# A change to a kernel

A Trainium2 kernel in Tile. Each change is traced through the code before it is run; then its result is given, and at the end why.

## The inputs

From the reference program:

~~~python
D_MODEL = 1024
BATCH = 1
SEQ = 2048
DEPTH = 2
N_MIXERS = 2
N_GLA = (DEPTH + 1) // N_MIXERS
N_RWKV = DEPTH // N_MIXERS
GLA_HEADS = 4
GLA_KEY_WIDTH = D_MODEL // 2
GLA_VAL_WIDTH = D_MODEL
GLA_DK = GLA_KEY_WIDTH // GLA_HEADS
GLA_DV = GLA_VAL_WIDTH // GLA_HEADS
GLA_GATE_RANK = 16
GLA_GATE_NORMALIZER = 16.0
GLA_CHUNK = 64
GLA_IN = 2 * GLA_KEY_WIDTH + 2 * GLA_VAL_WIDTH + GLA_GATE_RANK
RWKV_HEAD = 64
RWKV_WIDTH = D_MODEL
RWKV_HEADS = RWKV_WIDTH // RWKV_HEAD
RWKV_DECAY_RANK = 64
RWKV_ICLR_RANK = 64
RWKV_IN = 4 * RWKV_WIDTH + RWKV_DECAY_RANK + RWKV_ICLR_RANK
RMS_EPS = 1e-6
GN_EPS = 64e-5
kernel_name = "hybrid_gla_rwkv7_interleaved"
_first_inputs = setup_inputs
_narrow_inputs = setup_inputs
~~~

The reference program's inputs, by name, type and shape:

~~~text
x: float32 [1, 2048, 1024]
gla_pre_norm: float32 [1, 1024]
gla_w_in: float32 [1, 1024, 3088]
gla_w_alpha_up: float32 [1, 16, 512]
gla_b_alpha: float32 [1, 512]
gla_head_norm: float32 [1, 256]
gla_w_out: float32 [1, 1024, 1024]
gla_post_norm: float32 [1, 1024]
rwkv_pre_norm: float32 [1, 1024]
rwkv_w_in: float32 [1, 1024, 4224]
rwkv_mu: float32 [1, 4224]
rwkv_w0: float32 [1, 1024]
rwkv_w_decay_up: float32 [1, 64, 1024]
rwkv_a0: float32 [1, 1024]
rwkv_w_iclr_up: float32 [1, 64, 1024]
rwkv_k_k: float32 [1, 1024]
rwkv_k_a: float32 [1, 1024]
rwkv_r_k: float32 [1, 16, 64]
rwkv_ln_w: float32 [1, 1024]
rwkv_ln_b: float32 [1, 1024]
rwkv_w_out: float32 [1, 1024, 1024]
rwkv_post_norm: float32 [1, 1024]
~~~

## The kernel

This version passes the check below. Parts that the changes do not touch are left out, as marked.

~~~python
import heapq
import math
from contextlib import ExitStack
from types import SimpleNamespace
import concourse.bass as bass
import concourse.tile as tile
from concourse import mybir
from concourse._compat import with_exitstack
F32 = mybir.dt.float32
F32R = mybir.dt.float32r
AF = mybir.ActivationFunctionType
ALU = mybir.AluOpType
PSUM = bass.MemoryType.PSUM
DRAM = bass.MemoryType.DRAM
P = 128
T = 2048
# ... lines 17 to 19 left out
NH = T // HALF
TB = 512
NTB = HALF // TB
C = 64
NC_ = TB // C
GH, GDK, GDV = 4, 128, 256
SC = 128
NS = TB // SC
# ... lines 28 to 32 left out
        "gla_post_norm", "rwkv_pre_norm", "rwkv_w_in", "rwkv_mu", "rwkv_w0", "rwkv_w_decay_up", "rwkv_a0",
        "rwkv_w_iclr_up", "rwkv_k_k", "rwkv_k_a", "rwkv_r_k", "rwkv_ln_w", "rwkv_ln_b", "rwkv_w_out",
        "rwkv_post_norm"]
_OUTS = [((1, T, D), "float32")]
def _places(*groups):
    res = {}
    for name, p in groups:
        res.update((f"{name}{j}", q) for j, q in enumerate(p)) if isinstance(p, tuple) else res.update({name: p})
    return res
class Trunk:
    def __init__(self, ctx, tc, ins, out):
        self.tc, self.nc, self.i, self.out = tc, tc.nc, ins, out
        self.sb = ctx.enter_context(tc.tile_pool(name="sb", bufs=1))
        self.pp = ctx.enter_context(tc.tile_pool(name="pp", bufs=1, space=PSUM))
        self.dr = ctx.enter_context(tc.tile_pool(name="dr", bufs=1, space=DRAM))
        self.n = 0
        self.last = {}
        self.clock, self.events = None, []
# ... lines 51 to 57 stand in the diff
        return self.sb.tile([P, *shape], dt, tag=tag, name=f"{tag}_{self.n}", bufs=self.BUFS[tag])
    def const(self, name, shape, dt=F32):
        return self.sb.tile(shape, dt, tag=name, name=name, bufs=1)
    def ps(self, tag, shape):
        self.n += 1
        return self.pp.tile(shape, F32, tag=tag, name=f"ps_{tag}_{self.n}", bufs=self.PB[tag])
    def put(self, name, fn, base=None):
        if self.clock is None:
            fn()
            return
        self.n += 1
        t = (self.clock if base is None else base) + self.PLACE[name]
        heapq.heappush(self.events, (t, self.n, fn))
    def run(self, until):
        while self.events and self.events[0][0] < until:
            self.clock, _, fn = heapq.heappop(self.events)
            fn()
        self.clock = until
    def mm(self, out, lhsT, rhs, start=True, stop=True):
        return self.nc.tensor.matmul(out, lhsT, rhs, start=start, stop=stop)
    def order(self, key, ins):
        prev = self.last.get(key)
        if prev is not None:
            self.tc.add_manual_dep(ins.ins, prev.ins.name,
                                   mybir.DependencyInfo(mybir.DependencyClass.NoSync, mybir.DependencyReason.DATA),
                                   reason="accumulation groups of one bank")
        self.last[key] = ins
    def mm3(self, out, lh, ll, rh, rl, nk, lsel, rsel, key=None, first=True, last=True):
        n = 3 * nk
        j = 0
        for k in range(nk):
            for a, b in ((lh, rh), (lh, rl), (ll, rh)):
                ins = self.mm(out, lsel(a, k), rsel(b, k), start=first and j == 0, stop=last and j == n - 1)
                if key is not None:
                    self.order(key, ins)
                j += 1
    def blocksum(self, out, hi, lo):
        self.mm(out, self.bo, hi, stop=False)
        self.mm(out, self.bo, lo, start=False)
    def split(self, src, hi, lo, quick=False):
        g = self.nc.gpsimd
        if not quick:
            g.tensor_scalar(hi, src, 1.0, 0.0, op0=ALU.mult, op1=ALU.add)
# ... lines 101 to 103 left out
        for c in (slice(0, n), slice(n, 2 * n)):
            self.nc.scalar.copy(hi[:, c], src[:, c])
            self.nc.vector.tensor_sub(lo[:, c], src[:, c], hi[:, c].bitcast(F32))
    def wfetch(self, src, a, b, quick=False, more=None, tags=("wh", "wl", None)):
# ... lines 108 to 111 left out
        st = self.t(tags[2] or ("ws", "Ti")[self.raws % 2], 1024)[:, :w]
        V = lambda t: t.rearrange("p (k c) -> p k c", k=a)
        nc.sync.dma_start(V(st)[:, :, 0:b], src.rearrange("(k p) c -> p k c", p=P))
        if more is not None:
            nc.sync.dma_start(V(st)[:, :, b:], more.rearrange("(k p) c -> p k c", p=P))
        def split():
            hi, lo = (self.t(t, 1024, dt=F32R)[:, :w] for t in tags[:2])
            if quick is not None:
                self.split(st, hi, lo, quick)
                return V(hi), V(lo)
            def part(c):
                c = slice(c * w // 3, (c + 1) * w // 3)
                nc.scalar.copy(hi[:, c], st[:, c])
                nc.gpsimd.tensor_sub(lo[:, c], st[:, c], hi[:, c].bitcast(F32))
            return V(hi), V(lo), [lambda c=c: part(c) for c in range(3)]
        return split
    def eighths(self, src, done, then):
# ... lines 129 to 131 left out
        def load(k):
            st = self.t("qs", TB)
            self.nc.sync.dma_start(st, src[k * P:(k + 1) * P, :])
            def high():
                self.nc.scalar.copy(hi[:, k, :], st)
                self.put("part.low", low)
            def low():
                self.nc.vector.tensor_sub(lo[:, k, :], st, hi[:, k, :].bitcast(F32))
                then()
            self.put("part.high", high)
        return [lambda k=k: load(k) for k in range(NK)]
    def setup(self, ahead=True):
        nc, i = self.nc, self.i
        g = nc.gpsimd
        if ahead:
            staged = [self.t("A", D) for _ in range(4)]
            gb = [self.t("bv", TB) for _ in range(2)]
# ... lines 149 to 153 left out
        ident = self.ident = self.const("ident", [P, P])
        g.memset(ident, 0.0)
        g.affine_select(out=ident, in_=ident, compare_op=ALU.not_equal, fill=1.0, base=0, pattern=[[-1, P]],
                        channel_multiplier=1)
        cc = self.cc = self.const("cc", [P, 6])
        for j, v in enumerate((1.0, 15 * math.log(2.0), GN_EPS, -0.5)):
            g.memset(cc[:, j:j + 1], v)
        self.one, self.c15, self.geps, self.nhalf = (cc[:, j:j + 1] for j in range(4))
# ... lines 162 to 165 left out
        self.ys = [[self.dr.tile([D, TB], F32, tag=f"ys_{l}_{q}", name=f"ys_{l}_{q}", bufs=1)
                    for q in range(NH * NTB)] for l in range(2)]
    def constants(self):
        nc, g, ident = self.nc, self.nc.gpsimd, self.ident
        mk = self.mask = self.const("mask", [P, P])
# ... lines 171 to 188 left out
        for h in (0, 64):
            g.tensor_scalar(cen[h:h + 64, h:h + 64], ident[h:h + 64, h:h + 64], 1.0, -1.0 / 64, op0=ALU.mult,
                            op1=ALU.add)
# ... lines 192 to 194 left out
        X = mybir.AxisListType.X
        nc.vector.tensor_reduce(m4q, ident.rearrange("p (q r c) -> p q r c", q=4, r=4), axis=X, op=ALU.add)
        nc.vector.tensor_reduce(m4, m4q.rearrange("p q r -> p r q"), axis=X, op=ALU.add)
        nc.vector.tensor_reduce(id32, ident.rearrange("p (q j) -> p j q", q=4), axis=X, op=ALU.add)
        m2 = self.m2 = self.const("m2", [P, 2])
        nc.vector.tensor_reduce(m2, m4.rearrange("p (u h) -> p u h", u=2), axis=X, op=ALU.add)
        mask16 = self.mask16 = self.const("mask16", [P, 32])
        g.memset(mask16[:, 16:32], 0.0)
        nc.vector.tensor_reduce(mask16[:, 0:1], id32[:, 16:32], axis=X, op=ALU.add)
        nc.vector.tensor_copy(mask16[:, 1:16], mask16[:, 0:1].broadcast_to([P, 15]))
# ... lines 205 to 207 left out
        self.Q = [self.t(t, GDV) for t in ("Tl", "TD", "TT", "wt")]
# ... lines 209 to 212 left out
    def params(self):
        nc, i = self.nc, self.i
        rows = self.t("L", 1024)
        vecs = [("mu", i["rwkv_mu"], 33), ("w0", i["rwkv_w0"], 8), ("a0", i["rwkv_a0"], 8), ("kk", i["rwkv_k_k"], 8),
                ("ka", i["rwkv_k_a"], 8), ("rk", i["rwkv_r_k"], 8), ("lw", i["rwkv_ln_w"], 8),
                ("lb", i["rwkv_ln_b"], 8), ("ba", i["gla_b_alpha"], 4), ("gh", i["gla_head_norm"], 2)]
        tot = sum(v[2] for v in vecs)
# ... lines 220 to 226 left out
        tp = self.ps("tp", [P, 512])
        nc.tensor.transpose(tp[:, 0:tot], rows[0:tot, 0:P], self.ident[0:tot, 0:tot])
        prm = self.const("prm", [P, tot])
        nc.vector.tensor_copy(prm, tp[:, 0:tot])
# ... lines 231 to 234 left out
        for dst, src, bias in (("omu", "mu", 1.0), ("nw0", "w0", 0.0), ("na0", "a0", 0.0), ("oka", "ka", 1.0)):
            nc.vector.tensor_scalar(self.v[dst], self.v[src], -1.0, bias, op0=ALU.mult, op1=ALU.add)
    def yrows(self, layer, half, j):
        q, c = divmod(8 * half + j, 4)
        return self.ys[layer][q][:, c * P:(c + 1) * P]
    def rstd(self, ss, n):
        nc = self.nc
        w = ss.shape[1]
        u = self.t("s1", 8)
        nc.vector.tensor_scalar(u[:, 0:w], ss, 1.0 / n, RMS_EPS, op0=ALU.mult, op1=ALU.add)
        r = self.t("s1", 8)
        nc.gpsimd.tensor_tensor(r[:, 0:w], u[:, 0:w], self.nhalf.broadcast_to([P, w]), op=ALU.pow)
        return r[:, 0:w]
    def norms(self, src, gb, done, staged=None):
# ... lines 249 to 253 left out
        if staged is None:
            pair = [self.t("A", D) for _ in range(2)]
        def square(j):
# ... lines 257 to 261 left out
            ss = self.t("s1", 8)
            ins = nc.scalar.activation(lo[:, :, j * P:(j + 1) * P], xt.rearrange("p (k c) -> p k c", k=NK), AF.Square,
                                       accum_out=ss[:, 0:1])
            if staged is None:
                self.order("start", ins)
            xts[j], rs[j] = xt, self.rstd(ss[:, 0:1], D)
        def scale(j):
            for kg in range(2):
                c2 = slice(kg * TB, (kg + 1) * TB)
                nc.vector.scalar_tensor_tensor(xts[j][:, c2], xts[j][:, c2], rs[j], gb[kg], op0=ALU.mult, op1=ALU.mult)
        def turn(j, kg):
            cols = slice(j * P, (j + 1) * P)
            tp = self.ps("tp", [P, 4, P])
            for k in range(4):
                nc.tensor.transpose(tp[:, k, :], xts[j][:, (kg * 4 + k) * P:(kg * 4 + k + 1) * P], self.ident)
            o = hi[:, kg * 4:kg * 4 + 4, cols]
            res = nc.scalar.copy(o, tp)
            nc.vector.tensor_sub(lo[:, kg * 4:kg * 4 + 4, cols], tp, o.bitcast(F32))
            return res
        return square, scale, turn
    def prenorm(self, src, gb, done):
        square, scale, turn = self.norms(src, gb, done)
        square(0)
        scale(0)
        for j in range(4):
            if j < 3:
                square(j + 1)
                scale(j + 1)
            for kg in range(2):
                yield self.PRE[0] + self.PRE[1] * (2 * j + kg)
                turn(j, kg)
    def acc(self, py, y, W):
        for k in range(NK):
            if k % 2 == 0:
                yield
            for m, (a, b) in enumerate(((0, 0), (0, 1), (1, 0))):
                self.mm(py, y[a][:, k, :], W[b][:, k, :], start=k == 0 and m == 0, stop=k == NK - 1 and m == 2)
    def outfirst(self, j, y, W):
        py = self.ps("pj", [P, TB])
        yield from self.acc(py, y, W)
        o = self.t(("kx", "rx")[j % 2], TB)
        self.nc.scalar.copy(o, py)
        self.nc.sync.dma_start(self.raw[j * P:(j + 1) * P, :], o)
    def outproj(self, take, W, g, res, dst, raw=None, g2=None, h2=None):
# ... lines 306 to 311 left out
        for ch, t in enumerate(gb2):
            nc.sync.dma_start(t, g2[0, c2(ch)].partition_broadcast(P))
        def finish(half, j, py, ss):
# ... lines 315 to 332 left out
            for ch in range(2):
                nc.vector.scalar_tensor_tensor(hs[ch], xt[ch], r, gb2[ch], op0=ALU.mult, op1=ALU.mult)
                tp = self.ps("ch", [P, 4, P])
# ... lines 336 to 344 left out
        for grp in groups:
            py = {}
# ... lines 347 to 362 left out
    def layer1out(self, x):
# ... lines 364 to 366 left out
        for ch in range(2):
            rh = self.t("R", NK, TB, dt=F32R)
            rl = self.t("R", NK, TB, dt=F32R)
            for k in range(NK):
                st = self.t(("kx", "rx")[k % 2], TB)
# ... lines 372 to 389 left out
        for _ in proj:
# ... lines 391 to 402 left out
        a(o, o, AF.Exp, scale=-1.0)
# ... lines 404 to 455 left out
    def load_alpha(self, h):
        us = self.t("us", 2, P)
        for r in (0, 16, 32):
            self.nc.sync.dma_start(us[r:r + 16, 0, :], self.i["gla_w_alpha_up"][0, :, h * P:(h + 1) * P])
        up = self.uh[0:48, 0, :]
# ... lines 461 to 463 left out
    def start(self, proj, norms, load, fetched, loaded):
        square, scale, turn = norms
# ... lines 466 to 514 left out
    def gla_proj(self, u, half, h, nxt, tbs, hT, take, ads, res):
# ... lines 516 to 528 left out
        def face(tb):
            tp = self.ps("tp", [P, NS, SC])
# ... lines 531 to 536 left out
            pz = self.ps("tp", [P, TB])
# ... lines 538 to 572 left out
        for tb, o in zip(tbs, res):
            v = o[2] = self.t("A", NS, GDV)
            pv = [self.ps(t, [P, w]) for t in ("ch", "ch", "pj", "pj")]
# ... lines 576 to 597 left out
        for which in self.feats(h, (2, 3, 4, 5)):
            W = take()
            for tb, o in zip(tbs, res):
# ... lines 601 to 607 left out
                else:
                    if u % 2 == 0:
                        if b == 0:
                            sg = self.t("ra", 2, TB)
# ... lines 612 to 617 left out
    def gla_rec(self, half, h, tb, span, q, k, v, sg, f):
        nc = self.nc
        at = lambda p: span[0] + span[1] * p
        Q = self.Q[h]
        yield at(self.REC[0])
        pt = self.ps("tp", [P, NS, SC])
# ... lines 624 to 635 left out
        pa = self.ps("tp", [P, NS, SC])
# ... lines 637 to 645 left out
        def pair(tag, x):
            t = self.t(tag, 2, GDV, dt=F32R)
            nc.scalar.copy(t[:, 0], x)
            (nc.vector if tag == "wa" else nc.gpsimd).tensor_sub(t[:, 1], x, t[:, 0].bitcast(F32))
            return t[:, 0], t[:, 1]
        def three(out, a, b, start, stop, key=None):
            for j, (x, y) in enumerate(((0, 0), (0, 1), (1, 0))):
                ins = self.mm(out, a[x], b[y], start=start and j == 0, stop=stop and j == 2)
                if key is not None:
                    self.order(key, ins)
        Qb = self.t("BK", 2, GDV)
        Qf = self.t("y", 2, GDV)
        Qn = Qb[:, 1, :]
        nc.gpsimd.tensor_scalar(Qn, Q, f[:, 4:5], 0.0, op0=ALU.mult, op1=ALU.add)
        og = [self.t("BK", 2, GDV) for _ in range(2)]
        ss = self.t("s1", 8)
        po = None
        Qhl, vhl = pair("wa", Qn), pair("qs", v[:, 0, :])
        for n in range(NS):
            yield at(self.REC[2] + self.REC[3] * n)
            if n % 2 == 0:
                po = self.ps(("y", "x")[n // 2], [P, 2, GDV])
            key = po.tensor.name
            pS = self.ps("tp", [P, GDV])
            three(pS, (kh[:, n, :], kl[:, n, :]), vhl, True, True)
            ab = [((atth[:, n, :], attl[:, n, :]), vhl), ((qh[:, n, :], ql[:, n, :]), Qhl)]
            for j, (a, b) in enumerate(reversed(ab) if n == 0 else ab):
                three(po[:, n % 2, :], a, b, j == 0, j == 1, key)
            if n < NS - 1:
                vhl = pair(("S", "qs")[n % 2], v[:, n + 1, :])
            nc.gpsimd.tensor_scalar(Qf[:, n % 2, :], Qn, f[:, n:n + 1], 0.0, op0=ALU.mult, op1=ALU.add)
            Qn = Q if n == NS - 1 else Qb[:, n % 2, :]
            nc.vector.scalar_tensor_tensor(Qn, pS, f[:, n:n + 1], Qf[:, n % 2, :], op0=ALU.mult, op1=ALU.add)
# ... lines 679 to 687 left out
        for b in range(2):
            yield at(self.REC[4] + self.REC[5] * b)
            pt = self.ps("tp", [P, NS, SC])
            for n in range(NS):
                nc.tensor.transpose(pt[:, n, :], og[n // 2][:, n % 2, b * P:(b + 1) * P], self.ident)
            oT = self.t(("sq", "BK")[b], TB)
            nc.vector.scalar_tensor_tensor(oT, pt.rearrange("p a b -> p (a b)"), self.v["gh"][:, b:b + 1], sg[b],
# ... lines 695 to 697 left out
    def shifted(self, name, pp, blk, o, then):
# ... lines 699 to 701 left out
        def last():
            nc.vector.scalar_tensor_tensor(o, pp, self.v["omu"][:, blk:blk + 1], ts[:, 0:TB], op0=ALU.mult, op1=ALU.add)
            if then is not None:
                then()
            self.put(name + ".carry", lambda: nc.gpsimd.tensor_scalar(cr, ts[:, TB:TB + 1], 1.0, 0.0, op0=ALU.mult,
                                                                      op1=ALU.add))
        def previous():
            nc.scalar.activation(ts[:, 1:TB + 1], pp, AF.Copy, scale=self.v["mu"][:, blk:blk + 1])
            self.put(name + ".sum", last)
        nc.gpsimd.tensor_scalar(ts[:, 0:1], cr, 1.0, 0.0, op0=ALU.mult, op1=ALU.add)
        self.put(name + ".mu", previous)
    def projw(self, name, hT, W, blk, o, then=None):
        pp = self.ps("pj", [P, TB])
        for k in range(NK):
            if k % 2 == 0:
                yield
            for m, (a, b) in enumerate(((0, 0), (0, 1), (1, 0))):
                self.mm(pp, W[a][:, k, :], hT[b][:, k, :], start=k == 0 and m == 0, stop=k == NK - 1 and m == 2)
        self.shifted(name, pp, blk, o, then)
    def lowrank(self, o, res):
        nc = self.nc
        H = (slice(0, 64), slice(64, 128))
        z = o[0:64, :]
        def tanh1():
            nc.scalar.activation(z, z, AF.Exp, scale=-2.0)
            self.put("tanh2", tanh2)
        def tanh2():
            nc.vector.tensor_scalar(z, z, 1.0, None, op0=ALU.add)
# ... lines 730 to 733 left out
        def tanh4():
            nc.vector.tensor_scalar(z, z, 2.0, -1.0, op0=ALU.mult, op1=ALU.add)
            self.put("high", high)
        def high():
            res.extend(self.t(t, TB, dt=F32R) for t in ("xw", "xa"))
            for h, x in zip(H, res):
                nc.scalar.copy(x[h], o[h])
            self.put("low", low)
        def low():
            for h, x in zip(H, res):
                nc.vector.tensor_sub(o[h], o[h], x[h].bitcast(F32))
            self.put("swap", swap)
        def swap():
            ps = self.ps("tp", [P, TB])
            for h in range(2):
                self.mm(ps[H[1 - h]], self.ident[H[h], H[h]], o[H[h]])
            self.put("face", lambda: face(ps))
        def face(ps):
            nc.scalar.copy(res[0][H[1]], ps[H[1]])
            nc.vector.tensor_copy(res[1][H[0]], ps[H[0]])
        self.put("tanh1", tanh1)
    def load_up(self, hp):
        i = self.i
        us = self.up = self.t("us", 2, P)
        for b, w in enumerate((i["rwkv_w_decay_up"], i["rwkv_w_iclr_up"])):
            for h in (0, 64):
                self.nc.sync.dma_start(us[h:h + 64, b, :], w[0, :, hp * P:(hp + 1) * P])
    def split_up(self, j):
        g, us = self.nc.gpsimd, self.up
        if j == 0:
            g.tensor_scalar(self.uh, us, 1.0, 0.0, op0=ALU.mult, op1=ALU.add)
            return
        for b in range(2):
            q = slice(64 * b, 64 * b + 64)
# ... lines 768 to 770 left out
    EARLY = 2
    SPAN = (0.6, 1, 1)
    END = (12, 12, 12, 12)
    def rwkv(self, g, out):
        nc, i = self.nc, self.i
        w, wo = i["rwkv_w_in"][0], i["rwkv_w_out"][0]
        off = dict(kx=8, rx=0, vx=16, sg=24, wa=32)
        steps = [(half, hp, tb) for half in range(NH) for tb in range(NTB) for hp in range(NHP)]
        N = len(steps)
        hT, W, tiles, parts = [], [], {}, []
        keys, blocks = [], []
        for n in range(-1, N + 1):
            m = n + 1
            if m < N:
                keys += [("wa", m)] * (m % NHP == 0) + [("kx", m), ("rx", m), ("vx", m)]
            if n >= N - 1:
                keys += [("out", j) for j in ((0, 1), (2, 3))[n - N + 1]]
            sg = n if n < self.EARLY else n - 1
            keys += [("sg", sg)] * (n >= 0 and (n == 0 or sg >= self.EARLY or n < self.EARLY))
# ... lines 790 to 798 left out
        def fetch():
            nxt.raw = None
            if blocks:
                src, a, b, quick = (*blocks.pop(0), False)[:4]
                st = self.t("ws", 1024)
                nc.sync.dma_start(st.rearrange("p (k c) -> p k c", k=a), src.rearrange("(k p) c -> p k c", p=P))
                nxt.raw = st, quick
        def split(name):
            if nxt.raw is None:
                return
            st, quick = nxt.raw
            pair = []
            ready.append(pair)
            def high():
                hi, lo = (self.t(t, 1024, dt=F32R) for t in ("wh", "wl"))
                pair.extend(x.rearrange("p (k c) -> p k c", k=NK) for x in (hi, lo))
                if quick:
                    self.split(st, hi, lo, True)
                    fetch()
                else:
                    nc.gpsimd.tensor_scalar(hi, st, 1.0, 0.0, op0=ALU.mult, op1=ALU.add)
                    self.put(name + ".low", lambda: low(hi, lo))
            def low(hi, lo):
                nc.gpsimd.tensor_sub(lo, st, hi.bitcast(F32))
                fetch()
            if quick:
                high()
            else:
                self.put(name + ".high", high)
        def more():
            if parts and len(blocks) < 25:
                self.put("part", parts.pop(0))
        def take(name="out"):
            split(name)
            if parts and len(blocks) >= 25 and len(blocks) % self.EVERY == 0:
                self.put("part", parts.pop(0))
            return ready.pop(0)
        def stream():
            for name, m in keys:
# ... lines 838 to 840 left out
                half, hp, tb = steps[m]
                blk = off[name] + (hp if name != "wa" else 0)
# ... lines 843 to 848 left out
                if name == "sg" and (m == 0 or hp == NHP - 1):
# ... lines 850 to 852 left out
                    else:
                        ch = q - NH * NTB
                        parts.extend(self.eighths(wo[:, ch * TB:(ch + 1) * TB], W, more))
# ... lines 856 to 859 left out
        for m, t in enumerate(self.first):
            k = slice(2 * m, 2 * m + 2)
            nc.scalar.copy(hi[:, k, :], t)
            (nc.gpsimd if m == 3 else nc.vector).tensor_sub(lo[:, k, :], t, hi[:, k, :].bitcast(F32))
        self.S = self.t("S", NHP, C)
        nc.gpsimd.memset(self.S, 0.0)
        self.ul = self.t("ul", 2, P, dt=F32R)
        for b in range(2):
            q = slice(64 - 64 * b, 128 - 64 * b)
            nc.gpsimd.tensor_scalar(self.ul[q, b, :], self.ident[q, :], 0.0, 0.0, op0=ALU.mult, op1=ALU.add)
        self.Ti = self.t("Ti", NC_, 2 * C)
        nc.gpsimd.memset(self.Ti, 0.0)
# ... lines 872 to 878 left out
        for _ in range(4 * 4 + 1):
            next(filler)
        self.clock = 0.0
        with self.tc.manual_schedule(engines={mybir.EngineType.PE, mybir.EngineType.DVE, mybir.EngineType.Activation,
                                              mybir.EngineType.Pool}):
            for n in range(N + 3):
                cnt = (12 if n == self.EARLY else 16) + self.MORE[n % NHP] * (n < N - NHP) if n + 1 < N else self.END[n + 1 - N]
                names = [f"f{c}" for c in range(16) if cnt > 12 or c % 4 != 3] + [f"e{c}" for c in range(cnt - 16)]
                for f in names:
                    self.put(f, lambda: next(filler, None), n)
                if n < N:
                    half, hp, tb = steps[n]
                    nx = steps[n + 1][1] if n + 1 < N else None, steps[n + 2][1] if n + 2 < N else None
                    self.step(n, half, hp, tb, tiles["x", n - hp], nx, tiles)
                self.run(n + 1)
            self.run(N + 9)
        self.clock = None
# ... lines 896 to 911 stand in the diff
        ("inv_t", 1.4268), ("inv_tt", 1.5042), ("inv_tt2", 1.7010), ("k_mul", 0.3125), ("k_rate", 0.2612),
# ... lines 913 to 938 stand in the diff
    PRE = 0.2, 0.1
    def merge(self, *gens):
        act = [[next(g, None), j, g] for j, g in enumerate(gens)]
        while True:
            act = [a for a in act if a[0] is not None]
            if not act:
                return
            a = min(act, key=lambda a: (int(a[0] * self.SLOTS + 1e-6), a[1]))
            a[0] = next(a[2], None)
    def step(self, n, half, hp, tb, wa, nx, tiles):
        nc = self.nc
        act, dve, pool = nc.scalar, nc.vector, nc.gpsimd
        col = lambda name: self.v[name][:, hp:hp + 1]
        V3 = lambda a: a.rearrange("p (c t) -> p c t", c=NC_)
        f1 = lambda a: a.rearrange("p c t -> p (c t)")
        H = (slice(0, 64), slice(64, 128))
        hf = [slice(j * NC_ // 2, (j + 1) * NC_ // 2) for j in range(2)]
        put = lambda name, fn: self.put(name, fn, n)
        T = SimpleNamespace()
        def piece(fn):
            put(fn.__name__, fn)
        def pieces(count):
            return lambda fn: [put(f"{fn.__name__}{j}", lambda j=j: fn(j)) for j in range(count)]
        @piece
        def zero():
            T.s = self.t("s", NC_, C + 1)
            pool.memset(T.s[:, :, 0:1], 0.0)
            T.s1 = T.s[:, :, 1:C + 1]
        @piece
        def pw():
            T.pw = self.ps("tp", [P, TB])
            for u in (self.uh, self.ul):
                self.mm(T.pw, u[:, 0, :], wa[0], start=u is self.uh, stop=u is self.ul)
        @piece
        def s_exp():
            act.activation(T.s1, V3(T.pw), AF.Exp, scale=-1.0, bias=col("nw0"))
        @piece
        def s_ln():
            act.activation(T.s1, T.s1, AF.Ln, bias=self.one)
        @piece
        def s_inv():
            act.activation(T.s1, T.s1, AF.Exp, scale=-1.0)
        @piece
        def scan():
            T.ep = self.t("ce", NC_, C + 1)
            dve.tensor_tensor_scan(f1(T.ep), self.m520, f1(T.s), 0.0, op0=ALU.mult, op1=ALU.add)
        @piece
        def e_minus():
            T.em = V3(f1(T.s)[:, 0:TB])
            act.activation(T.em, T.ep[:, :, 1:C + 1], AF.Exp, scale=KAPPA)
        @piece
        def e_plus():
            act.activation(f1(T.ep), f1(T.ep), AF.Exp, scale=-KAPPA)
        @piece
        def ends():
            T.pc = self.t("cs", 8)
            pool.tensor_scalar(T.pc, T.ep[:, :, C], 1.0, 0.0, op0=ALU.mult, op1=ALU.add)
        @piece
        def pa():
            T.pa = self.ps("tp", [P, TB])
            for u in (self.uh, self.ul):
                self.mm(T.pa, u[:, 1, :], wa[1], start=u is self.uh, stop=u is self.ul)
# ... lines 1001 to 1006 left out
        def a_exp():
            T.a = self.t("a", TB)
            act.activation(T.a, T.pa, AF.Exp, scale=-1.0, bias=col("na0"))
        @piece
        def a_ln():
            act.activation(T.a, T.a, AF.Ln, bias=self.one)
        @piece
        def a_inv():
            act.activation(T.a, T.a, AF.Exp, scale=-1.0)
        @pieces(2)
        def ae(j):
            if j == 0:
                T.ae = [self.t(t, NC_ // 2, C) for t in ("TD", "TT")]
            pool.tensor_tensor(T.ae[j], V3(T.a)[:, hf[j]], T.em[:, hf[j]], op=ALU.mult)
        @piece
        def k_rate():
            pool.tensor_scalar(T.a, T.a, col("ka"), col("oka"), op0=ALU.mult, op1=ALU.add)
# ... lines 1024 to 1028 left out
        def kk():
            T.kk = self.t("kkx", TB)
            pool.tensor_scalar(T.kk, tiles["kx", n], col("kk"), 0.0, op0=ALU.mult, op1=ALU.add)
# ... lines 1032 to 1043 left out
        def pn():
            T.pn = self.ps("tp", [P, TB])
            self.blocksum(T.pn, T.hl[:, 0, :], T.hl[:, 1, :])
        @piece
        def n_ln():
            act.activation(T.sq, T.pn, AF.Ln, scale=2.0 ** 30)
        @piece
        def n_exp():
            act.activation(T.sq, T.sq, AF.Exp, scale=-0.5, bias=self.c15)
# ... lines 1053 to 1056 left out
        def bk_k():
            T.bk = self.t("bk", NC_, 3 * C)
            dve.tensor_mul(T.bk[:, :, C:2 * C], V3(T.k), T.em)
        @piece
        def ra_a():
            T.ra = self.t("ra", NC_, 2 * C)
            dve.tensor_mul(T.ra[:, :, 0:C], V3(T.kk), T.ep[:, :, 0:C])
        @pieces(2)
        def bk_b(j):
            dve.scalar_tensor_tensor(T.bk[:, hf[j], 0:C], V3(T.kk)[:, hf[j]], -1.0, T.ae[j], op0=ALU.mult, op1=ALU.mult)
        @piece
        def bk_copy():
            act.copy(T.bk[64:128, :, 2 * C:], T.bk[64:128, :, 0:C])
            T.lh = T.bk[H[0], :, 0:2 * C], T.bk[H[1], :, C:3 * C]
        @piece
        def ra_r():
            T.r = tiles["rx", n]
            pool.tensor_tensor(T.ra[:, :, C:], V3(T.r), T.ep[:, :, 1:C + 1], op=ALU.mult)
        @pieces(2)
        def pv(j):
            if j == 0:
                T.pv = self.ps("tp", [P, NC_ // 2, 2, C])
                T.v = tiles["vx", n]
            for j in (2 * j, 2 * j + 1):
                self.mm(T.pv[:, j], T.v[:, 2 * j * C:2 * (j + 1) * C], self.cen)
        @pieces(2)
        def ve(cg):
            if cg == 0:
                T.ve = [self.t("ve", 4, 2, C) for _ in range(2)]
            v = T.ve[cg]
            for e in range(2):
                for h in range(2):
                    act.copy(v[H[1 - h], e::2, h, :], T.pv[H[e], 2 * cg:2 * cg + 2, h, :])
# ... lines 1090 to 1092 left out
        @piece
        def r_high():
            T.rh = self.t("kkx", TB, dt=F32R)
            act.copy(T.rh, T.r)
        @piece
        def r_low():
            T.rl = self.t("s", TB, dt=F32R)
            dve.tensor_sub(T.rl, T.r, T.rh.bitcast(F32))
        @piece
        def pb():
            T.pb = self.ps("tp", [P, TB])
            self.blocksum(T.pb, T.rh, T.rl)
        @piece
        def bonus():
            T.bv = self.t("bv", TB)
            dve.tensor_mul(T.bv, T.pb, T.v)
        @pieces(4)
# ... lines 1110 to 1116 stand in the diff
                T.pA[cg] = [self.ps("tp", [P, 4, 2 * C]) for _ in range(2)]
            for c in (2 * j, 2 * j + 1):
                for h in range(2):
                    self.mm(T.pA[cg][h][:, c % 4, :], T.lh[h][:, c, :], T.ra[H[h], c, :])
# ... lines 1121 to 1127 stand in the diff
            if j == 0:
                T.AD = self.t("AD", 16, 2, NC_)
# ... lines 1130 to 1136 stand in the diff
                T.pB = [self.ps("tp", [P, NC_, C]) for _ in range(2)]
            for c in range(4 * j, 4 * j + 4):
                for h in range(2):
                    nc.tensor.transpose(T.pB[h][:, c, :], T.lh[h][:, c, :], self.ident[H[h], H[h]])
        @pieces(2)
        def tokens(h):
            if h == 0:
                T.BK = [self.t("BK", 4, 2, C) for _ in range(2)]
            for cg in range(2):
                act.copy(T.BK[cg][:, :, h, :], T.pB[h][:, cg * 4:cg * 4 + 4, :])
        @piece
        def lanes():
            L = self.t("L", 1024)
            T.L = L[:, 0:512].rearrange("p (t s) -> p t s", t=16)
            T.M = L[:, 512:768].rearrange("p (t s) -> p t s", t=16)
            T.E = L[:, 768:1024].rearrange("p (i m) -> p i m", i=32)
            dve.transpose(T.L, T.AD.rearrange("p t u c -> p (t u) c").unsqueeze(2).broadcast_to([P, 32, 2, NC_]))
        @pieces(2)
        def pick(u):
            if u == 0:
                dve.tensor_scalar(T.M, T.L[:, :, 0:16], self.m2[:, 0:1], None, op0=ALU.mult)
            else:
                dve.scalar_tensor_tensor(T.M, T.L[:, :, 16:32], self.m2[:, 1:2], T.M, op0=ALU.mult, op1=ALU.add)
        @pieces(28)
        def elim(j):
            s = 1 + j // 2
            m = 15 - s
            if j % 2 == 0:
                T.u = self.t("pp", 72)[:, 0:m * s].rearrange("p (t j) -> p t j", t=m)
                dve.tensor_mul(T.u, T.M[:, s + 1:16, s:s + 1].broadcast_to([P, m, s]),
                               T.M[:, s:s + 1, 0:s].broadcast_to([P, m, s]))
# ... lines 1168 to 1170 left out
        def unit_diag():
            pool.memset(T.M.rearrange("p t s -> p (t s)")[:, 0:256:17], 1.0)
        @pieces(4)
        def spread(j):
            half, u = divmod(j, 2)
            o, x, k = T.E[:, 16 * u:16 * u + 16, :], T.M[:, :, 8 * half:8 * half + 8], self.m4[:, 2 * u + half:2 * u + half + 1]
            if half == 0:
                dve.tensor_scalar(o, x, k, None, op0=ALU.mult)
            else:
                dve.scalar_tensor_tensor(o, x, k, o, op0=ALU.mult, op1=ALU.add)
        @piece
        def inv_t():
            T.TD = self.t("TD", NC_, 32)
            dve.transpose(T.TD.rearrange("p c (r m) -> p m r c", r=4), T.E.rearrange("p i m -> p m i"))
        @piece
        def inv_tt():
            T.TT = self.t("TT", NC_, 32)
            dve.transpose(f1(T.TT), f1(T.TD))
        @piece
        def pL():
            T.pL = self.ps("x", [P, NC_, 32])
            for c in range(NC_):
# ... lines 1193 to 1199 stand in the diff
            dve.tensor_mul(T.W, T.pL, self.mask16.unsqueeze(1).broadcast_to([P, NC_, 32]))
        @piece
        def pM():
            T.pM = self.ps("x", [P, NC_, 32])
            for c in range(NC_):
                for q in range(4):
                    q = slice(32 * q, 32 * q + 32)
                    self.mm(T.pM[q, c, :], T.TT[q, c, :], T.W[q, c, :])
        @piece
        def inv_add():
            dve.tensor_add(T.TD, T.pM, T.TD)
        @piece
        def inv_tt2():
            dve.transpose(f1(T.TT), f1(T.TD))
        @piece
        def pW():
            T.pW = self.ps("x", [P, NC_, 32])
# ... lines 1217 to 1223 stand in the diff
                T.wt = self.t("wt", NC_, 32)
            a1 = slice(64 * h + 32, 64 * h + 64)
            act.copy(T.wt[a1], T.pW[a1])
        @pieces(4)
        def Ti(q):
            b = slice(32 * q, 32 * q + 32)
            if q < 2:
                act.copy(self.Ti[b, :, b], T.TD[b])
            else:
                pool.tensor_scalar(self.Ti[b, :, b], T.TD[b], 1.0, 0.0, op0=ALU.mult, op1=ALU.add)
        @piece
        def pT():
            T.pT = self.ps("x", [P, NC_, 32])
            for c in range(NC_):
                for h in range(2):
                    a1 = slice(64 * h + 32, 64 * h + 64)
                    self.mm(T.pT[a1, c, :], T.TT[a1, c, :], T.wt[a1, c, :])
        @pieces(2)
        def Tl(h):
# ... lines 1243 to 1253 stand in the diff
                T.X0 = self.t("sq", 4, 2 * C)
            if j == 2:
# ... lines 1256 to 1262 stand in the diff
            if cg:
                T.pX1 = pX
            else:
                T.pX0 = pX
# ... lines 1267 to 1324 stand in the diff
            act.activation(T.y2, T.y, AF.Square)
        @piece
        def y_high():
            T.yh = self.t("sq", TB, dt=F32R)
            act.activation(T.yh, T.y, AF.Square)
        @piece
        def y_low():
            T.yl = self.t("a", TB, dt=F32R)
            dve.tensor_sub(T.yl, T.y2, T.yh.bitcast(F32))
        @piece
        def pg():
            T.pg = self.ps("ch", [P, TB])
            self.blocksum(T.pg, T.yh, T.yl)
        @piece
        def g_ln():
            act.activation(T.y2, T.pg, AF.Ln, scale=1.0 / C, bias=self.geps)
        @piece
        def g_exp():
            act.activation(T.y2, T.y2, AF.Exp, scale=-0.5)
        @piece
        def y_norm():
            pool.tensor_tensor(T.y, T.y, T.y2, op=ALU.mult)
        @piece
        def y_bonus():
            dve.scalar_tensor_tensor(T.y, T.y, col("lw"), T.bv, op0=ALU.mult, op1=ALU.add)
        @piece
        def sg_exp():
            T.g = tiles["sg", n]
            act.activation(T.y2, T.g, AF.Exp, scale=-1.0)
        @piece
        def sg_ln():
            act.activation(T.y2, T.y2, AF.Ln, bias=self.one)
        @piece
        def sg_inv():
            act.activation(T.y2, T.y2, AF.Exp, scale=-1.0)
        @piece
        def sg_mul():
            pool.tensor_tensor(T.g, T.g, T.y2, op=ALU.mult)
        @piece
        def y_gate():
            dve.scalar_tensor_tensor(T.g, T.y, col("lb"), T.g, op0=ALU.add, op1=ALU.mult)
            nc.sync.dma_start(self.ys[1][NTB * half + tb][hp * P:(hp + 1) * P, :], T.g)
# ... lines 1367 to 1391 left out
~~~

## The check

Each version is built for the chip and then run in the instruction-level simulator with its race detector on. The run must end, and the outputs must be finite and agree with the reference within bounds. A version can fail by a data race, a semaphore race, a deadlock, NaN or inf, wrong values, a read of memory that it has not written, or a refusal by the build. The simulator fills memory that was never written with NaN and refuses most reads of bytes that still belong to an earlier tile. Tile gives a tile its slot at its first write; tiles of one tag take their slots in the order in which the code first writes them, while other ready work may be reordered; a deadlock over slots is found when the kernel is built. The race detector takes semaphore waits and drains, with what follows from them, as order. Queue order serves between TensorE's matmuls and transposes, except in the row-tile case below; on another engine it does not order a compute instruction's write after an earlier compute instruction's read, whatever the distance. It also counts as data races, when nothing orders them, two engines on one PSUM bank and 32-partition quadrant, reads included; two matmuls from different row tiles of one tiling mode into one bank and quadrant; and two Pool instructions in which different Q7 cores both read or both write the same 16 partitions, the cores being counted from each operand's start partition. A wait on an engine's compute instruction covers its earlier compute instructions. Most reads of SBUF or PSUM bytes last written under another tensor's name are refused, padding included.

## Change 1, to the kernel above

~~~diff
--- before.py
+++ after.py
@@ -51,7 +51,7 @@
         self.raws = 0
     BUFS = dict(R=4, S=1, ul=1, ws=1, Ti=1, wh=2, wl=2, qs=1, A=5, ra=3, ve=5, BK=4, bk=1, kx=2, rx=2, vx=2, sg=2, bv=3, ts=1, s=1, ce=1,
                 a=1, kkx=1, sq=1, y=1, AD=1, L=1, Tl=1, TD=1, TT=1, pp=1, wt=1, wa=1, xw=1, xa=1, us=1,
-                st=4, cs=4, s1=8)
+                cs=4, s1=8)
     PB = dict(pj=2, tp=2, x=1, ch=2, y=1)
     def t(self, tag, *shape, dt=F32):
         self.n += 1
@@ -896,16 +896,15 @@
         for _ in filler:
             pass
     END = (12, 12, 12, 12)
-    PLACE = _places(
-        ("TX", (1.9642, 1.9856, 2.2823, 2.3628)), ("Ti", (1.7211, 1.8763, 1.6703, 1.9007)), ("Tl", (1.8994, 1.8838)),
-        ("X", (1.7106, 1.7241, 1.6413, 1.9238)), ("a_exp", 0.1197), ("a_inv", 0.1681), ("a_ln", 0.1216),
-        ("ae", (0.1924, 0.2177)), ("alpha", (1.8582, 1.9247, 2.3329, 2.1147)), ("bk_b", (0.4215, 0.4536)),
+    PLACE = _places( ("Ti", (1.7211, 1.8763, 1.6703, 1.9007)), ("Tl", (1.8994, 1.8838)),
+        ("X", (1.7106, 1.7241, 1.6413, 1.9238)), ("a_exp", 0.157), ("a_inv", 0.1681), ("a_ln", 0.158),
+        ("ae", (0.1924, 0.2177)), ("bk_b", (0.4215, 0.4536)),
         ("bk_copy", 0.4550), ("bk_k", 0.3998), ("bonus", 1.0840), ("diag", (0.6751, 0.7248, 0.7507, 0.7475)),
         ("e", (0.3702, 0.1433, 0.4119, 0.3762)), ("e_minus", 0.1244), ("e_plus", 0.2538),
         ("elim", (0.8700, 0.8890, 0.8899, 0.8950, 0.8963, 0.9509, 0.9536, 0.9633, 0.9637, 0.9830, 1.0073, 1.0099,
           1.0675, 1.0742, 1.1112, 1.1136, 1.1287, 1.1307, 1.1308, 1.1347, 1.1495, 1.1496, 1.1617, 1.1898, 1.1903,
           1.2292, 1.2729, 1.2730)),
-        ("ends", 0.4197), ("ev", (2.0257, 2.1421, 2.2822, 2.3566, 2.4895, 2.6762, 2.7407, 2.8442)),
+        ("ends", 0.4197),
         ("f", (0.1851, 0.0000, 0.1017, 0.6747, 0.3522, 0.8974, 0.4961, 0.4790, 0.6567, 0.3299, 0.4693, 0.2685,
           0.7641, 0.2393, 0.8354, 1.1372)),
         ("face", 0.0152), ("g_exp", 3.6018), ("g_ln", 3.5776), ("high", 0.0429), ("inv_add", 1.6624),
@@ -913,26 +912,28 @@
         ("kk", 0.0000), ("kk_high", 0.2197), ("kk_low", 0.2613), ("kk_sq", 0.2037), ("kx.carry", 0.0000),
         ("kx.high", 0.0333), ("kx.low", 0.0090), ("kx.mu", 0.0000), ("kx.sum", 0.0925), ("lanes", 0.7937),
         ("low", 0.1144), ("low16", 1.4848), ("mask", (0.6106, 0.6639, 0.7474, 0.7436)), ("n_exp", 0.3252),
-        ("n_ln", 0.3236), ("next_state", (2.0869, 2.2337, 2.3229, 2.4517, 2.5656, 2.7072, 2.7806, 3.0673)),
+        ("n_ln", 0.3236),
         ("out.high", 0.0681), ("out.low", 0.0065), ("pA", (0.5597, 0.5762, 0.6998, 0.6999)), ("pB", (0.7726, 0.8133)),
-        ("pL", 1.4802), ("pM", 1.6082), ("pS", (2.0839, 2.1967, 2.3133, 2.4004, 2.5610, 2.6770, 2.7713, 2.8443)),
-        ("pT", 1.8743), ("pW", 1.7057), ("pX", (1.9072, 2.0258)), ("pa", 0.1004), ("part", 0.0158),
-        ("part.high", 0.1685), ("part.low", 0.0069), ("pb", 0.9748),
-        ("pe", (1.9641, 2.1317, 2.2414, 2.3499, 2.4894, 2.6092, 2.7138, 2.7895)), ("pg", 3.5349),
-        ("pick", (0.8325, 0.8476)), ("pn", 0.3124), ("pv", (0.1330, 0.2176)), ("pw", 0.0000), ("r_high", 0.5036),
+        ("pL", 1.4802), ("pM", 1.6082),
+        ("pT", 1.8743), ("pW", 1.7057), ("pX", (1.9072, 2.0258)), ("pa", 0.1550), ("part", 0.0158),
+        ("part.high", 0.1685), ("part.low", 0.0069), ("pb", 0.9748), ("pg", 3.5349),
+        ("pick", (0.8325, 0.8476)), ("pn", 0.3124), ("pv", (0.94, 0.95)), ("pw", 0.0000), ("r_high", 0.5036),
         ("r_low", 0.7926), ("r_mul", 0.4681), ("ra_a", 0.4276), ("ra_r", 0.4661), ("rx.carry", 0.0791),
         ("rx.high", 0.0388), ("rx.low", 0.0414), ("rx.mu", 0.0264), ("rx.sum", 0.0900), ("s_exp", 0.0737),
         ("s_inv", 0.1069), ("s_ln", 0.1015), ("scan", 0.1217), ("sg.carry", 0.0037), ("sg.high", 0.0510),
         ("sg.low", 0.0981), ("sg.mu", 0.1311), ("sg.sum", 0.0444), ("sg_exp", 3.7623), ("sg_inv", 3.7631),
         ("sg_ln", 3.7630), ("sg_mul", 3.8291),
-        ("sp", (1.8477, 2.1139, 2.2822, 2.3505, 2.5049, 2.6862, 2.7138, 2.8313)),
         ("spread", (1.2802, 1.2833, 1.4209, 1.2856)), ("state", 1.4350), ("swap", 0.3499), ("tanh1", 0.0548),
         ("tanh2", 0.1303), ("tanh3", 0.0000), ("tanh4", 0.0103), ("tokens", (0.8611, 0.9166)), ("unit", 0.4181),
-        ("unit_diag", 1.0995), ("up", (0.5939, 0.6638, 0.9101)), ("ve", (0.3293, 0.4031)), ("vx.carry", 0.0949),
+        ("unit_diag", 1.0995), ("up", (0.5939, 0.6638, 0.9101)), ("ve", (0.945, 0.97)), ("vx.carry", 0.0949),
         ("vx.high", 0.0035), ("vx.low", 0.1693), ("vx.mu", 0.0639), ("vx.sum", 0.0403), ("wa.carry", 0.0000),
         ("wa.high", 0.0479), ("wa.low", 0.0106), ("wa.mu", 0.0761), ("wa.sum", 0.0037), ("wt", (1.8476, 1.8477)),
-        ("y_bonus", 3.7435), ("y_copy", 3.0224), ("y_gate", 3.9107), ("y_high", 3.4326), ("y_low", 3.4564),
-        ("y_norm", 3.6978), ("y_sq", 3.4327), ("zero", 0.0000),
+        ("y_bonus", 3.7435), ("y_copy", (2.94, 2.97)), ("y_gate", 3.9107), ("y_high", 3.4326), ("y_low", 3.4564),
+        ("y_norm", 3.6978), ("y_sq", 3.4327), ("zero", 0.0000), ("Z", (2.03, 2.06)), ("alpha", (1.93, 1.94, 1.95, 1.96)),
+        ("eye", (1.935, 1.945, 1.955, 1.965)), ("turn", (2.0, 2.04)), ("turned", (2.02, 2.05)),
+        ("pG", (2.07, 2.08, 2.12, 2.13)), ("G", (2.09, 2.10, 2.14, 2.15)),
+        ("pS", (2.11, 2.2, 2.3, 2.4, 2.5, 2.6, 2.7, 2.8)), ("next_state", (2.12, 2.21, 2.31, 2.41, 2.51, 2.61, 2.71, 2.81)),
+        ("py", (2.93, 2.96)),
     )
     SLOTS = 16
     REC = 0.09, 0.15, 0.35, 0.13, 0.9, 0.05
@@ -1110,7 +1111,7 @@
         def pA(j):
             cg = j // 2
             if j == 0:
-                T.A = [self.t("A", 4, 2, 2 * C) for _ in range(2)]
+                T.A = [self.t("A", 4, 2, 2, C) for _ in range(2)]
             if j == 0:
                 T.pA = {}
             if j % 2 == 0:
@@ -1121,7 +1122,8 @@
         @pieces(4)
         def mask(j):
             cg, h = divmod(j, 2)
-            dve.tensor_mul(T.A[cg][:, :, h, :], T.pA[cg][h], self.mask.unsqueeze(1).broadcast_to([P, 4, 2 * C]))
+            V = lambda a: a.rearrange("p c (b t) -> p c b t", b=2)
+            dve.tensor_mul(T.A[cg][:, :, :, h, :], V(T.pA[cg][h]), V(self.mask.unsqueeze(1).broadcast_to([P, 4, 2 * C])))
         @pieces(4)
         def diag(j):
             cg, h = divmod(j, 2)
@@ -1130,7 +1132,7 @@
             for b in range(2):
                 q = slice(64 * h + 32 * b, 64 * h + 32 * b + 32)
                 act.copy(T.AD[q, :, :, cg * 4:cg * 4 + 4].rearrange("p t u c -> p c u t"),
-                         T.A[cg][q, :, h, 32 * b:32 * b + 32].rearrange("p c (u t) -> p c u t", u=2))
+                         T.A[cg][q, :, 0, h, 32 * b:32 * b + 32].rearrange("p c (u t) -> p c u t", u=2))
         @pieces(2)
         def pB(j):
             if j == 0:
@@ -1193,7 +1195,7 @@
                 for h in range(2):
                     for b in range(2):
                         q = slice(64 * h + 32 * b, 64 * h + 32 * b + 32)
-                        self.mm(T.pL[q, c, :], T.A[c // 4][q, c % 4, h, 32 * b:32 * b + 32], T.TD[q, c, :])
+                        self.mm(T.pL[q, c, :], T.A[c // 4][q, c % 4, 0, h, 32 * b:32 * b + 32], T.TD[q, c, :])
         @piece
         def low16():
             T.W = self.t("Tl", NC_, 32)
@@ -1217,7 +1219,7 @@
             for c in range(NC_):
                 for h in range(2):
                     a0, a1 = slice(64 * h, 64 * h + 32), slice(64 * h + 32, 64 * h + 64)
-                    self.mm(T.pW[a1, c, :], T.A[c // 4][a0, c % 4, h, 32:64], T.TD[a0, c, :])
+                    self.mm(T.pW[a1, c, :], T.A[c // 4][a0, c % 4, 0, h, 32:64], T.TD[a0, c, :])
         @pieces(2)
         def wt(h):
             if h == 0:
@@ -1243,11 +1245,6 @@
             a1 = slice(64 * h + 32, 64 * h + 64)
             act.copy(self.Ti[a1, :, 64 * h:64 * h + 32], T.pT[a1])
         @pieces(4)
-        def alpha(j):
-            cg, h = divmod(j, 2)
-            pool.tensor_scalar(T.A[cg][H[h], :, h, 0:C], T.ra[H[h], cg * 4:cg * 4 + 4, 0:C], 1.0, 0.0, op0=ALU.mult,
-                               op1=ALU.add)
-        @pieces(4)
         def X(j):
             cg, h = divmod(j, 2)
             if j == 0:
@@ -1256,7 +1253,7 @@
                 T.X1 = self.t("a", 4, 2 * C)
             X = T.X1 if cg else T.X0
             act.copy(X[H[h], :, 0:C], T.BK[cg][H[h], :, h, :])
-            act.copy(X[H[h], :, C:], T.A[cg][H[h], :, h, C:])
+            act.copy(X[H[h], :, C:], T.A[cg][H[h], :, 1, h, :])
         @pieces(2)
         def pX(cg):
             pX = self.ps("x", [P, 4, 2 * C])
@@ -1267,58 +1264,70 @@
             X = T.X1 if cg else T.X0
             for cc in range(4):
                 self.mm(pX[:, cc, :], self.Ti[:, 4 * cg + cc, :], X[:, cc, :])
+        @pieces(2)
+        def Z(cg):
+            T.Z[cg] = T.X1 if cg else T.X0
+            act.copy(T.Z[cg], T.pX1 if cg else T.pX0)
         @pieces(4)
-        def TX(j):
+        def alpha(j):
             cg, h = divmod(j, 2)
-            pX = T.pX1 if cg else T.pX0
-            act.copy(T.BK[cg][H[h], :, h, :], pX[H[h], :, 0:C])
-            act.copy(T.A[cg][H[h], :, h, C:], pX[H[h], :, C:])
-        T.S, T.sp, T.pe, T.pS = {0: self.S[:, hp, :]}, {}, {}, {}
+            pool.tensor_scalar(T.A[cg][H[h], :, :, h, :], T.ra[H[h], cg * 4:cg * 4 + 4, :].rearrange("p c (b t) -> p c b t", b=2), 1.0, 0.0, op0=ALU.mult, op1=ALU.add)
+        @pieces(4)
+        def eye(j):
+            cg, h = divmod(j, 2)
+            pool.tensor_scalar(T.BK[cg][H[h], :, h, :], self.ident[H[h], H[h]].unsqueeze(1).broadcast_to([64, 4, C]), 1.0,
+                               0.0, op0=ALU.mult, op1=ALU.add)
+        @pieces(2)
+        def turn(cg):
+            T.pt[cg] = self.ps("tp", [P, 4, 2, C])
+            for cc in range(4):
+                nc.tensor.transpose(T.pt[cg][:, cc], T.A[cg][:, cc, 0].rearrange("p h t -> p (h t)"), self.ident)
+        @pieces(2)
+        def turned(cg):
+            act.copy(T.A[cg][:, :, 0], T.pt[cg])
+        @pieces(4)
+        def pG(j):
+            cg = j // 2
+            if j % 2 == 0:
+                T.pG[cg] = [self.ps("tp", [P, 4, 2 * C]) for _ in range(2)]
+            for cc in (2 * (j % 2), 2 * (j % 2) + 1):
+                for h in range(2):
+                    self.mm(T.pG[cg][h][:, cc, :], T.A[cg][H[h], cc, 0].rearrange("p h t -> p (h t)"), T.Z[cg][H[h], cc, :])
+        @pieces(4)
+        def G(j):
+            cg, h = divmod(j, 2)
+            for o, x in ((T.BK[cg][:, :, h, :], slice(0, C)), (T.A[cg][:, :, 1, h, :], slice(C, 2 * C))):
+                dve.tensor_add(o, T.pG[cg][h][:, :, x], o)
+        T.Z, T.pt, T.pG, T.pS, T.py = {}, {}, {}, {}, {}
         @piece
         def state():
-            act.copy(T.ve[0][H[0], 0, 0, :], T.S[0][H[0]])
-            act.copy(T.ve[0][H[1], 0, 1, :], T.S[0][H[1]])
-        @pieces(NC_)
-        def sp(c):
-            T.sp[c] = self.t("st", C)
-            pool.tensor_scalar(T.sp[c], T.S[c], T.pc[:, c:c + 1], 0.0, op0=ALU.mult, op1=ALU.add)
-        @pieces(NC_)
-        def pe(c):
-            cg, cc = divmod(c, 4)
-            T.pe[c] = self.ps("ch", [P, C])
-            for h in range(2):
-                self.mm(T.pe[c][H[h]], T.A[cg][:, cc, h, 0:C], T.ve[cg][:, cc, h, :])
-        @pieces(NC_)
-        def ev(c):
-            cg, cc = divmod(c, 4)
-            act.copy(T.ve[cg][H[0], cc, 0, :], T.pe[c][H[0]])
-            act.copy(T.ve[cg][H[1], cc, 1, :], T.pe[c][H[1]])
+            act.copy(T.ve[0][H[0], 0, 0, :], self.S[H[0], hp, :])
+            act.copy(T.ve[0][H[1], 0, 1, :], self.S[H[1], hp, :])
         @pieces(NC_)
         def pS(c):
             cg, cc = divmod(c, 4)
-            T.pS[c] = self.ps("ch", [P, C])
-            for h in range(2):
-                self.mm(T.pS[c][H[h]], T.BK[cg][:, cc, h, :], T.ve[cg][:, cc, h, :])
-            if c == 0:
-                T.py = self.ps("y", [P, NC_, C])
-            key = T.py.tensor.name
-            for h in range(2):
-                self.order((key, h), self.mm(T.py[H[h], c, :], T.S[c][H[h]], T.ra[H[h], c, C:], stop=False))
-            for h in range(2):
-                self.order((key, h), self.mm(T.py[H[h], c, :], T.ve[cg][:, cc, h, :], T.A[cg][:, cc, h, C:], start=False))
+            T.pS[c] = self.ps("ch", [P, 2, C])
+            self.mm(T.pS[c], T.BK[cg][:, cc], T.ve[cg][:, cc])
         @pieces(NC_)
         def next_state(c):
-            p_c = T.pc[:, c:c + 1]
-            if c < NC_ - 1:
-                v = T.ve[(c + 1) // 4][:, (c + 1) % 4]
-                for h in range(2):
-                    dve.scalar_tensor_tensor(v[H[h], h, :], T.pS[c][H[h]], p_c[H[h]], T.sp[c][H[h]], op0=ALU.mult, op1=ALU.add)
-            T.S[c + 1] = self.t("st", C) if c < NC_ - 1 else self.S[:, hp, :]
-            dve.scalar_tensor_tensor(T.S[c + 1], T.pS[c], p_c, T.sp[c], op0=ALU.mult, op1=ALU.add)
-        @piece
-        def y_copy():
-            T.y = self.t("y", TB)
-            act.copy(T.y, f1(T.py))
+            for h in range(2):
+                o = T.ve[(c + 1) // 4][H[h], (c + 1) % 4, h, :] if c < NC_ - 1 else self.S[H[h], hp, :]
+                x, k = T.pS[c][H[h], h, :], T.pc[H[h], c:c + 1]
+                if h == 0:
+                    dve.tensor_scalar(o, x, k, None, op0=ALU.mult)
+                else:
+                    act.activation(o, x, AF.Copy, scale=k)
+        @pieces(2)
+        def py(cg):
+            T.py[cg] = self.ps("y", [P, 4, 2, C])
+            for cc in range(4):
+                self.mm(T.py[cg][:, cc], T.ve[cg][:, cc], T.A[cg][:, cc, 1])
+        @pieces(2)
+        def y_copy(cg):
+            if cg == 0:
+                T.y = self.t("y", TB)
+            for h in range(2):
+                act.copy(V3(T.y)[H[h], cg * 4:cg * 4 + 4], T.py[cg][H[h], :, h, :])
         @piece
         def y_sq():
             T.y2 = self.t("ce", TB)
~~~

### Trace

Step 1. The hunks in order.
- `BUFS`: tag `st` goes. `A=5`, `ve=5`, `BK=4`, `a=1`, `sq=1`, `y=1` and `PB` (`tp=2`, `x=1`, `ch=2`, `y=1`) stay.
- `PLACE`: `TX`, `ev`, `pe`, `sp` go. `Z`, `eye`, `turn`, `turned`, `pG`, `G`, `py` enter. `alpha`, `pS`, `next_state`, `y_copy`, `pv`, `ve`, `pa`, `a_exp`, `a_ln` move.
- `T.A`: shape becomes [P,4,2,2,C], index (c, b, h, t).
- `mask`, `diag`, `pL`, `pW`, `X`: indices follow the new layout.
- `TX` is replaced by `Z`, an in-place write of tags `sq` and `a`.
- `alpha` writes both b planes. `eye`, `turn`/`turned`, `pG`, `G` are new, on Pool, PE/ACT, PE and DVE.
- `pe`, `ev`, `sp` are gone. `pS` is one matmul, `next_state` writes `ve` or `self.S`, and `py` is batched per cg on PSUM tag `y`.

Step 2. Layout. `V(T.pA[cg][h])` is [P,4,2,64] and goes to `T.A[cg][:, :, :, h, :]`, [P,4,2,64]. The h=0 and h=1 writes cover all 1024 floats. `diag` reads `[q, :, 0, h, 32b:32b+32]`, the former first C columns. `X` reads `[H[h], :, 1, h, :]`, the former second C columns. The shapes agree.

Step 3. Algebra. Formerly rows H[h] of `ve` became e = Ae^T ve, and the state was p(S + Zb^T e + K^T v). Now `eye` puts I in rows H[h] of `BK[:, :, h]`, and `G` adds Ae·Zb over all rows, so `pS` gives S + K^T v + Zb^T Ae^T ve on its diagonal blocks. `next_state` multiplies by p_c and reads `T.pS[c][H[h], h, :]`, exactly those blocks. For y, `alpha` puts r in rows H[h] of plane 1 and `G` adds Ae·Zr; `py[H[h], :, h, :]` is the wanted block. Off-diagonal blocks are finite and unread. The values are equivalent.

Step 4. Does `turned` destroy something `pG` or `G` needs? Plane 0 becomes its transpose, rows (h t). `pG` uses `A[H[h], cc, 0]` as lhsT [64,128] against `Z[H[h], cc, :]` [64,128], giving [128,128]. `G` touches only plane 1 and `BK`. Plane 0 is not needed afterwards. The h=0 and h=1 matmuls are different row tiles, but `T.pG[cg]` holds two PSUM tiles of 4·128·4 = 2048 bytes, one bank each, so they never share a bank.

Step 5. Engine legality. `alpha` and `eye` on Pool read and write SBUF only. `G` on DVE has one PSUM input and one SBUF input. `Z`, `turned` and `y_copy` are ACT reads of PSUM. `pS` and `py` pass [P,2,C] as lhsT, 128 contiguous columns; whether the builder wants a flattened form is not visible in the printed lines.

Step 6. Tag `a`, one slot: `X1` is first written at 1.6413 and last read by `pG(3)` at n+2.13. The next writer, step n+2's `a_exp`, is at 2.157, after it. Tag `sq`: `X0` is last read by `pG(1)` at 2.08; the `kk_sq` piece stands later, at 2.2037. PSUM `x`: `pX(1)` at 2.0258 needs `Z(0)` on ACT at 2.03. ACT's earlier `turned(0)` at 2.02 needs only PE's `turn(0)` at 2.0. No cycle arises there.

Step 7. Tag `ve`, 5 slots, two per step. Steps n and n+1 hold four, and `ve[0]` of n+2 (2.945) takes the fifth. `ve[1]` at 2.97 needs `ve[0]` of n, last read by `py(0)` at 2.93, which comes earlier. Tag `BK`, 4 slots: `tokens` of n+2 at 2.8611 comes after `pS(7)` at 2.8. Both fit.

Step 8. Tag `A`, 5 slots, two per step. First writes are `mask(0)` at +0.6106 for cg 0 and `mask(3)` at +0.7436 for cg 1, just ahead of `mask(2)` at +0.7474. Take steps 0, 1, 2:
- step 0: A0 at 0.6106, A1 at 0.7436 (slots 1, 2);
- step 1: at 1.6106 and 1.7436 (slots 3, 4);
- step 2: A0 at 2.6106 (slot 5), A1 at 2.7436 needs a freed slot.

Which slot is free at 2.7436? Formerly step 0's A0 was last read by `pS(3)` at 2.4004. Now its last reader is `self.mm(T.py[cg][:, cc], T.ve[cg][:, cc], T.A[cg][:, cc, 1])` in `py(0)` at 2.93. Step 0's A1 is read by `py(1)` at 2.96. Step 1's tiles live longer. So DVE's `mask(3)` of step 2 waits for PE's `py(0)` of step 0.

Step 9. Can PE reach `py(0)` at 2.93 without that mask? PE, DVE, ACT and Pool are under `manual_schedule`, so their order is that of `run`. `pS(7)` at 2.8 needs `next_state(6)`, whose DVE half is at 2.71, ahead of the mask; that is no obstacle. But PE also has step 2's `pB(0)` at 2.7726: `T.pB = [self.ps("tp", ...) for _ in range(2)]`, written by its transposes. Tag `tp` has two slots, and both hold `T.pA[1][0]` and `T.pA[1][1]`, written by `pA(2)` and `pA(3)` at 2.6998 and 2.6999. Only `mask(2)` and `mask(3)` read them. Thus `pB(0)` waits for the masks, the masks wait for an `A` slot, the slot waits for `py(0)`, and `py(0)` stands behind `pB(0)` on PE. The cycle closes.

Step 10. Could another tile lighten the count? Tag `A` has other users in `setup`, `norms` and `gla_proj`; a live one would only take slots away. Nothing printed changes the 5. In the middle, step n+2 meets the same cycle against step n. In the tail, with no step n+2, it vanishes, but step 2 has already met it.

Step 11. Ranking. The slot cycle is fixed by `PLACE`, `A=5` and `tp=2`, holds on every schedule, and would be found during the build as a deadlock before any value is computed. The unflattened lhsT is only an open question. The forecast is a deadlock over the slots of `A` at step 2's cg 1 mask.

Verdict before the run: it deadlocks (chance of passing: 6 in 100).

### Result

The version deadlocked.

~~~text
DeadlockException: Deadlock detected!
Tile us_2787_11244 (needed by I-11245, InstDMACopy from kernel.py::760) is waiting for a slot of tag 'us' of pool 'sb' (bufs=1); all of that tag's slots are held by us_2469_10654.
Tile ws_2474_10674 (needed by I-10675, InstDMACopy from kernel.py::804) is waiting for a slot of tag 'ws' of pool 'sb' (bufs=1); all of that tag's slots are held by ws_2443_10508.
Tile qs_2760_11092 (needed by I-11093, InstDMACopy from kernel.py::134) is waiting for a slot of tag 'qs' of pool 'sb' (bufs=1); all of that tag's slots are held by qs_2710_10860.
Tile A_2436_10443 (needed by I-10557, InstTensorTensor from kernel.py::1126) is waiting for a slot of tag 'A' of pool 'sb' (bufs=5); all of that tag's slots are held by A_1832_9513, A_1833_9514, A_2126_9898, A_2127_9899, A_2435_10442.
Tile ps_tp_2451_10569 (needed by I-10571, InstMatmult from kernel.py::1142) is waiting for a slot of tag 'tp' of pool 'pp' (bufs=2); all of that tag's slots are held by ps_tp_2446_10517, ps_tp_2447_10518.
Tile wh_2471_10669 (needed by I-10671, InstTensorScalarPtr from kernel.py::819) is waiting for a slot of tag 'wh' of pool 'sb' (bufs=2); all of that tag's slots are held by wh_2406_10323, wh_2426_10428.
If the tiles on a line above must be live at the same time, raise bufs= for their tag or give some of them another tag.
  line 1397, in kernel: with tile.TileContext(nc, schedule_with_timeline_sim=True) as tc:
~~~

## Trying a fix

Steps 8 and 9 of the trace found this fault. `A_2436_10443` is step 2's second `A` tile, and the five holders are those step 8 counts. `ps_tp_2451_10569` is step 9's `pB(0)`. A repair must move `py(0)` ahead of that mask; `y_copy` can stay.

~~~diff
--- before.py
+++ after.py
@@ -934,5 +934,5 @@
         ("pG", (2.07, 2.08, 2.12, 2.13)), ("G", (2.09, 2.10, 2.14, 2.15)),
         ("pS", (2.11, 2.2, 2.3, 2.4, 2.5, 2.6, 2.7, 2.8)), ("next_state", (2.12, 2.21, 2.31, 2.41, 2.51, 2.61, 2.71, 2.81)),
-        ("py", (2.93, 2.96)),
+        ("py", (2.45, 2.96)),
     )
     SLOTS = 16
~~~

`py(0)` at 2.45 follows `next_state(2)` at 2.31, the last write of `ve[0]`, and precedes `mask(3)` at 2.7436, so five `A` slots suffice. PSUM `y` is free since the previous step's `y_copy(1)` at 1.97; `y_copy(0)` at 2.94 still follows that step's `y_gate` at 2.9107. SBUF totals do not change. The risk is a later cycle over the two `tp` slots around `turn(1)`, where `pw` and `pb` are also live. Chance of passing: 77 in 100.

The patched version passed the check.

The run confirms that moving `py(0)` alone cures the fault and that the outputs agree; it was not run on a chip. The feared cycle around `turn(1)` did not occur. The whole change stays, but PSUM `y` is held from 2.45 until the copy at 2.94. "A repair must move `py(0)` ahead of that mask" is too strong: a sixth `A` slot, if SBUF has room, would also break the ring. Nor does `py(0)` have to precede the mask, which runs on another engine: to break the ring it must stand ahead of step 2's `pB(0)` on PE.

## Why change 1 failed

A tile's slot returns only after its last access, here its last reader. On an engine in a fixed order, that reader must not stand behind an instruction that needs the slot's next writer to run first. The rule comes from the code and the message. Before the change `pS(3)`, at 2.4004, was the last reader of step n's first `A` tile, so a slot was free before 2.7436.

On a chip. The build stops while the instructions are being ordered, so no program exists and nothing reaches a chip.

The trace in hindsight. The forecast was right, and by the true cause; steps 8 and 9 decided it, and they hold. The patched version, which moves one number of `PLACE`, bears them out.

Step 5 left open whether the builder takes an unflattened `[P,2,C]` lhsT. The patched version keeps those operands, so the build and simulator accept them. Its outputs also bear out the algebra of steps 3 and 4 within the check's bounds. Step 10's repeat in middle steps was not seen, since the build stopped at the first ring, and its remark on other users of `A` rested partly on left-out lines.

To carry over. When a change in a manually ordered Tile kernel gives a tile a later last reader, compare that reader's place with the first write that needs the slot again, and look for an instruction ahead of the reader on its engine that waits, directly or through others, on that write.
